# A change to a kernel

A Trainium2 kernel in Tile. Each change is traced through the code before it is run; then its result is given, and at the end why.

## The inputs

From the reference program:

~~~python
D_MODEL = 1024
BATCH = 1
SEQ = 512
DEPTH = 2
GRID_W = 64
CTX_LEN = 256
N_BRANCH = 3
N_MOD = 6
ATTN_HEADS = D_MODEL // 256
ATTN_HD = 64
ATTN_VD = 2 * ATTN_HD
ATTN_W = ATTN_HEADS * ATTN_VD
QBLOCK = 128
ROPE_BASE = 10000.0
ROPE_AXIS_DIM = ATTN_HD // 2
ROPE_FREQS = ROPE_AXIS_DIM // 2
LAMBDA_INIT_BASE = 0.8
LAMBDA_INIT_AMP = 0.6
LAMBDA_INIT_RATE = 0.3
POOL_WINDOWS = (2, 4, 8, 16)
POOL_GROUPS = len(POOL_WINDOWS)
POOL_W = D_MODEL // 2
POOL_GC = POOL_W // POOL_GROUPS
HYENA_W = D_MODEL // 2
HYENA_ORDER = 2
HYENA_SHORT = 3
HYENA_BANDS = 16
HYENA_EMB = 2 * HYENA_BANDS + 1
HYENA_FFN = 64
HYENA_FAST_DECAY = 0.3
HYENA_SLOW_DECAY = 1.5
HYENA_TARGET = 1e-2
FFN_HIDDEN = -(-(8 * D_MODEL) // (3 * 256)) * 256
Q0 = 0
K0 = Q0 + ATTN_W
V0 = K0 + ATTN_W
P0 = V0 + ATTN_W
H0 = P0 + POOL_W
G0 = H0 + (HYENA_ORDER + 1) * HYENA_W
IN_W = G0 + N_BRANCH * D_MODEL
EPS = 1e-6
kernel_name = 'hybrid_diffattn_pool_hyena_dit'
~~~

The reference program's inputs, by name, type and shape:

~~~text
x: float32 [1, 512, 1024]
c: float32 [1, 1024]
ctx: float32 [1, 256, 1024]
c_ctx: float32 [1024]
w_mod: float32 [2, 1024, 6144]
b_mod: float32 [2, 6144]
norm1_g: float32 [2, 1024]
norm2_g: float32 [2, 1024]
w_in: float32 [2, 1024, 6656]
lam_qk: float32 [2, 4, 64]
subln_g: float32 [2, 128]
w_attn_o: float32 [2, 512, 1024]
w_pool: float32 [2, 4, 128, 128]
pool_scale: float32 [2, 512]
w_pool_o: float32 [2, 512, 1024]
w_short: float32 [2, 3, 1536]
b_short: float32 [2, 1536]
hf_w1: float32 [2, 33, 64]
hf_b1: float32 [2, 64]
hf_freq1: float32 [2, 64]
hf_w2: float32 [2, 64, 64]
hf_b2: float32 [2, 64]
hf_freq2: float32 [2, 64]
hf_w3: float32 [2, 64, 2048]
hy_bias: float32 [2, 2, 512]
w_hy_o: float32 [2, 512, 1024]
w_out: float32 [2, 1024, 1024]
w_ffn_in: float32 [2, 1024, 5632]
w_ffn_out: float32 [2, 2816, 1024]
final_g: float32 [1024]
~~~

## The kernel

This version passes the check below. Parts that the changes do not touch are left out, as marked.

~~~python
import math
from contextlib import ExitStack
import numpy as np
import concourse.bass as bass
import concourse.tile as tile
from concourse import mybir
from concourse._compat import with_exitstack
F32 = mybir.dt.float32
F32R = mybir.dt.float32r
AF = mybir.ActivationFunctionType
ALU = mybir.AluOpType
AX = mybir.AxisListType
P = 128
D = 1024
L = 512
C = 256
T = L + C
KD = 8
FH = 22
HEADS = 4
EPS = 1e-6
WIN = (2, 4, 8, 16)
PADC = 8
MAGIC = 12582912.0
INV2PI = 0.15915494309189535
PI_LO = 3.1415925
# ... lines 27 to 30 left out
NCOL = 121
FFN_PARTS = ((6, 6, 5, 5), (8, 7, 7))
GF = (((1, 1, 0), (0, 1, 1)) * 3 + ((1, 1, 1), (1, 2, 2)), ((2, 1, 2), (2, 1, 2), (2, 1, 2), (2, 2, 2)))
GF0 = (2, 0)
def constants():
    f = np.float32
    c = {}
    c["ident"] = np.eye(P, dtype=f)
    w = 2.0 * np.pi * (np.arange(P) + 0.5) / 256.0
    s = np.arange(P)
    ang = s[:, None] * w[None, :]
    c["dft"] = np.stack([np.cos(ang), -np.sin(ang)], 1).astype(f)
    ang = w[:, None] * (s[None, :] + 128)
    c["idft"] = np.stack([np.cos(ang) / 128.0, -np.sin(ang) / 128.0], 1).astype(f)
    sg = np.where(s % 2 == 0, 1.0, -1.0)
# ... lines 46 to 63 left out
    for n, base in ((L, 0), (C, L)):
        t01 = np.linspace(0.0, 1.0, n, dtype=np.float64).astype(f)
        tr = np.arange(n, dtype=f)
        an = (f(2.0 * math.pi) * tr)[:, None] * bands[None, :] / f(n)
        zz = np.concatenate([t01[:, None], np.cos(an), np.sin(an)], -1).astype(f)
        ex = np.exp(-t01[:, None] * deltas[None, :]).astype(f)
        nb = n // P
        z[:, 0, base:base + n] = zz.T
# ... lines 72 to 74 left out
        for m in range(-nb, nb):
            if m >= 0:
                v = ex[128 * m:128 * (m + 1)]
            else:
                t = 128 * (-m) - np.arange(P)
                v = np.where((t < n)[:, None], ex[np.minimum(t, n - 1)], 0.0)
            i = m + nb
            dec[q0 + i // 2, :, i % 2, :] = v
# ... lines 83 to 86 left out
    for g, wd in enumerate(WIN):
        hf = wd // 2
        for i in range(hf):
            edge[g, 0, i] = wd / (i + hf)
            edge[g, 1, i] = wd / (2 * hf - i) if i else 1.0
    c["edge"] = np.broadcast_to(edge.reshape(1, 64), (P, 64)).copy()
    return c
def layouts(inp):
    d = {}
    x = np.concatenate([inp["x"][0], inp["ctx"][0]], 0)
    d["ht"] = np.ascontiguousarray(x.T).reshape(KD, P, T)
    d["cc"] = np.ascontiguousarray(np.stack([inp["c"][0], inp["c_ctx"]], -1).reshape(KD, P, 2).transpose(1, 0, 2))
    cols = np.empty((2, P, NCOL), np.float32)
    for l in range(2):
        for r, n in ((R_N1, "norm1_g"), (R_N2, "norm2_g"), (R_BM, "b_mod"), (R_SUB, "subln_g"),
                     (R_PS, "pool_scale"), (R_WS, "w_short"), (R_BS, "b_short")):
            v = inp[n][l].reshape(-1, P)
            cols[l, :, r:r + v.shape[0]] = v.T
        for i, n in enumerate(("hf_b1", "hf_freq1", "hf_b2", "hf_freq2")):
            cols[l, 0:64, R_HF + i] = inp[n][l]
            cols[l, 64:128, R_HF + i] = inp[n][l]
    d["cols"] = cols
    def tiles(w, n):
        k, m = w.shape[1] // P, w.shape[2] // n
        return np.ascontiguousarray(w.reshape(-1, k, P, m, n).transpose(0, 3, 2, 1, 4)).reshape(-1, m, P, k * n)
    d["w_mod_first"] = tiles(inp["w_mod"][0:1, :, 0:2 * D], P)
    d["w_in"] = tiles(inp["w_in"], P)
    d["w_out"] = tiles(inp["w_out"], P)
    d["w_ffn_in"] = tiles(inp["w_ffn_in"], P)
    d["w_ffn_out"] = tiles(inp["w_ffn_out"], P)
    for n in ("w_attn_o", "w_pool_o", "w_hy_o"):
        d[n] = tiles(inp[n], 2 * P)
    for n in ("w_mod", "lam_qk", "w_pool", "hf_w1", "hf_w2", "hf_w3", "hy_bias", "final_g"):
        d[n] = np.ascontiguousarray(inp[n])
    return d
@with_exitstack
def build(ctx: ExitStack, tc: tile.TileContext, io: dict, out: bass.AP, dbg=None):
    nc = tc.nc
    V, A, PE, SP, G = nc.vector, nc.scalar, nc.tensor, nc.sync, nc.gpsimd
    cst = ctx.enter_context(tc.tile_pool(name="cst", bufs=1))
    sm = ctx.enter_context(tc.tile_pool(name="sm", bufs=4))
    wp = ctx.enter_context(tc.tile_pool(name="wp", bufs=2))
    keep = ctx.enter_context(tc.tile_pool(name="keep", bufs=1))
    dr = ctx.enter_context(tc.tile_pool(name="dr", bufs=1, space=bass.MemoryType.DRAM))
    uid = [0]
    def nm(s):
        uid[0] += 1
        return f"{s}{uid[0]}"
    ph = {}
    def phase(name, **tags):
        st = ExitStack()
        ph["pool"] = st.enter_context(tc.tile_pool(name=name, bufs=1, reuse_waits="tile"))
        ph["tags"] = tags
        return st
    def PT(tag, n, shape, dt=F32):
        size, cnt = ph["tags"][tag]
        assert int(np.prod(shape[1:])) * 4 <= size, (tag, n, shape)
        return ph["pool"].tile(shape, dt, tag=tag, name=nm(n), bufs=cnt)
    def TA(n, dt=F32R, shape=None):
        return keep.tile(shape or [P, T], dt, tag="a", name=nm(n), bufs=16)
    def TH(n, dt=F32):
        return keep.tile([P, T], dt, tag="h", name=nm(n), bufs=8)
    def TP(n, dt=F32, shape=None):
        return PT("p", n, shape or [P, min(ph["tags"]["p"][0] // 4, T)], dt)
    def TB(n, dt=F32, shape=None):
        return PT("b", n, shape or [P, 512], dt)
    def FB(tag, n, dt=F32, shape=None):
        return PT(tag if tag in ph["tags"] else "b", n, shape or [P, 512], dt)
    def SM(n, w, bufs=4):
        return sm.tile([P, w], F32, tag=f"sm{w}x{bufs}", name=nm(n), bufs=bufs)
    def CT(n, shape, dt=F32):
        return cst.tile(shape, dt, tag=n, name=n)
    ps = {}
    def open_psum(layer):
        st = ExitStack()
        ps["pool"] = st.enter_context(tc.tile_pool(name=f"ps{layer}", bufs=4, space=bass.MemoryType.PSUM))
        ps["layer"] = layer
        return st
    def PX(n="x"):
        return ps["pool"].tile([P, 512], F32, tag="x", name=nm(n), bufs=4)
    LAT, CTX = (0, L), (L, C)
    HALF = ((0, 256), (256, 256))
    class Acc:
        def __init__(self, rng):
            self.rng = rng
            if ps["layer"] == 0:
                t = ps["pool"].tile([P, 1024], F32, tag="d", name=nm("d"), bufs=2)
                self.aps = [t[:, c:c + n] for c, n in rng]
                end = rng[-1][0] + rng[-1][1]
                self.whole = [(t[:, rng[0][0]:end], rng[0][0], end - rng[0][0])]
            else:
                t = ps["pool"].tile([P, 512], F32, tag="d", name=nm("d"), bufs=4)
                self.aps = [t[:, c:c + n] if c < L else PX("dx")[:, 0:n] for c, n in rng]
                self.whole = [(a, c, n) for a, (c, n) in zip(self.aps, rng)]
        def segs(self):
            return [(a, c, n) for a, (c, n) in zip(self.aps, self.rng)]
        def pieces(self):
            return self.whole
    def split_to(hi, lo, src):
        A.copy(hi, src)
        V.tensor_tensor(out=lo, in0=src, in1=hi.bitcast(F32), op=ALU.subtract)
    def units(src, K, mts, xs, rng, evict):
        per = 2 if K <= 4 else 1
        def step(m):
            n = K * per * P
            raw = wp.tile([P, 1024], F32, tag="wr", name=nm("wr"), bufs=3)
            SP.dma_start(out=raw[:, 0:n], in_=src(m))
            wh = wp.tile([P, 1024], F32R, tag="wh", name=nm("wh"), bufs=2)
            wl = wp.tile([P, 1024], F32R, tag="wl", name=nm("wl"), bufs=2)
# ... lines 196 to 198 left out
            for j in range(per):
                acc = Acc(rng)
                for k in range(K):
                    for pi, (w, xi) in enumerate(((wh, 0), (wh, 1), (wl, 0))):
                        c0 = (k * per + j) * P
                        for o, c, nn in acc.segs():
                            PE.matmul(o, w[:, c0:c0 + P], x[k][xi][:, c:c + nn],
                                      start=(k == 0 and pi == 0), stop=(k == K - 1 and pi == 2))
                evict(m + j, acc)
        return [lambda m=m: step(m) for m in mts]
    def rstd(src, n, inv_n, name):
        t = SM(name + "t", n)
        V.tensor_scalar(out=t[:], in0=src, scalar1=inv_n, scalar2=EPS, op0=ALU.mult, op1=ALU.add)
        s = SM(name + "s", n)
        A.activation(s[:], t[:], AF.Sqrt)
        r = SM(name + "r", n)
        V.reciprocal(r[:], s[:])
        q = SM(name + "q", n)
        V.tensor_tensor(out=q[:], in0=r[:], in1=r[:], op=ALU.mult)
        V.tensor_tensor(out=q[:], in0=q[:], in1=t[:], op=ALU.mult)
        V.tensor_scalar(out=q[:], in0=q[:], scalar1=-0.5, scalar2=1.5, op0=ALU.mult, op1=ALU.add)
        r2 = SM(name + "z", n)
        V.tensor_tensor(out=r2[:], in0=r[:], in1=q[:], op=ALU.mult)
        return r2
    def spread(r, j0, n):
        dg = TB("dg")
        for j in range(n):
            V.tensor_scalar(out=dg[:, j * P:(j + 1) * P], in0=ident[:], scalar1=r[:, j0 + j:j0 + j + 1],
                            scalar2=None, op0=ALU.mult)
        o = PX("sp")
        PE.matmul(o[:, 0:n * P], ones[:], dg[:, 0:n * P], start=True, stop=True)
        return o[:, 0:n * P]
    def sumsq_add(st, hk, c0, n):
        cs = slice(c0, c0 + n)
        if c0 not in st:
            st[c0] = keep.tile([P, L], F32, tag="ssq", name=nm("ssq"), bufs=2)
            A.activation(st[c0][:, 0:n], hk[:, cs], AF.Square)
        else:
            sq = TB("sq")
            A.activation(sq[:, 0:n], hk[:, cs], AF.Square)
            V.tensor_tensor(out=st[c0][:, 0:n], in0=st[c0][:, 0:n], in1=sq[:, 0:n], op=ALU.add)
    def stats(src, n):
        o = PX("st")
        for j in range(n):
            PE.matmul(o[:, j:j + 1], src[:, j * P:(j + 1) * P], ones[:, 0:1], start=True, stop=True)
        return o[:, 0:n]
    def norm_range(hs, st, rng, g, sh, a):
        c0, n = rng
        s = 0 if c0 < L else 1
        r = rstd(stats(st[c0], n // P), n // P, 1.0 / D, "n")
        b = spread(r, 0, n // P)
        cs = slice(c0, c0 + n)
        for k in range(KD):
            if len(a) <= k:
                a.append((TA("ah"), TA("al")))
            hi, lo = a[k]
            t = TB("nt")
            V.scalar_tensor_tensor(out=t[:, 0:n], in0=hs[k][:, cs], scalar=g[s][:, k:k + 1], in1=b,
                                   op0=ALU.mult, op1=ALU.mult)
            A.activation(hi[:, cs], t[:, 0:n], AF.Identity, bias=sh[s][:, k:k + 1])
            V.scalar_tensor_tensor(out=lo[:, cs], in0=t[:, 0:n], scalar=sh[s][:, k:k + 1],
                                   in1=hi[:, cs].bitcast(F32), op0=ALU.add, op1=ALU.subtract)
    cols = [CT(f"cols{l}", [P, NCOL]) for l in range(2)]
    mods = [CT(f"mod{l}", [P, 48, 2]) for l in range(2)]
    cact = CT("cact", [P, 8, 2])
    def first_norm(hs):
        o = PX("mo")
        ov = o[:, 0:16].rearrange("p (m v) -> p m v", v=2)
        acc = [[TB("ma") for _ in range(2)] for _ in range(2)]
        st, sp = {}, {}
        for i in range(8):
            hv = [TA("wm", F32, [P, 512]) for _ in range(2)]
            for h in range(2):
                SP.dma_start(out=hv[h][:], in_=io["w_mod_first"][0, 8 + i, :, h * 512:(h + 1) * 512])
            if i < 4:
                t = PT("y", "wm", [P, 1024])
            elif i < 7:
                t = wp.tile([P, 1024], F32, tag="wr", name=nm("wr"), bufs=3)
            else:
                t = PT("u", "wm", [P, 1024])
            SP.dma_start(out=t[:], in_=io["w_mod"][0][i * P:(i + 1) * P, 0:1024])
            if i < 4:
                for k in (2 * i, 2 * i + 1):
                    SP.dma_start(out=hs[k][:], in_=io["ht"][k])
            for k in range(8):
                PE.matmul(ov[:, i, :], hv[k // 4][:, (k % 4) * P:(k % 4 + 1) * P], cact[:, k, :],
                          start=(k == 0), stop=(k == 7))
            for v in range(2):
                for h in range(2):
                    src = t[:, h * 512:(h + 1) * 512]
                    if i == 0:
                        V.tensor_scalar(out=acc[v][h][:], in0=src, scalar1=cact[:, i, v:v + 1], scalar2=None,
                                        op0=ALU.mult)
                    else:
                        V.scalar_tensor_tensor(out=acc[v][h][:], in0=src, scalar=cact[:, i, v:v + 1],
                                               in1=acc[v][h][:], op0=ALU.mult, op1=ALU.add)
            if i < 4:
                for k in (2 * i, 2 * i + 1):
                    for c0, n in (LAT, CTX):
                        sumsq_add(st, hs[k], c0, n)
            elif i == 4:
                for c0, n in (LAT, CTX):
                    r = rstd(stats(st[c0], n // P), n // P, 1.0 / D, "n")
                    sp[c0] = spread(r, 0, n // P)
            elif i < 7:
                c0, n = (LAT, CTX)[i - 5]
                for k in range(8):
                    V.tensor_tensor(out=hs[k][:, c0:c0 + n], in0=hs[k][:, c0:c0 + n], in1=sp[c0], op=ALU.mult)
        for v in range(2):
            for m in range(8):
                PE.matmul(o[:, 16 + v * 8 + m:17 + v * 8 + m], acc[v][m // 4][:, (m % 4) * P:(m % 4 + 1) * P],
                          ones[:, 0:1], start=True, stop=True)
        for v in range(2):
            V.tensor_tensor(out=mods[0][:, 8:16, v], in0=ov[:, :, v], in1=cols[0][:, R_BM + 8:R_BM + 16],
                            op=ALU.add)
            V.tensor_tensor(out=mods[0][:, 0:8, v], in0=o[:, 16 + v * 8:24 + v * 8],
                            in1=cols[0][:, R_BM:R_BM + 8], op=ALU.add)
        g, sh = norm_cols(0, 0, 2)
        a = []
        for k in range(8):
            hi, lo = TA("ah"), TA("al")
            for s, (c0, n) in enumerate((LAT, CTX)):
                cs = slice(c0, c0 + n)
                A.activation(hi[:, cs], hs[k][:, cs], AF.Identity, scale=g[s][:, k:k + 1], bias=sh[s][:, k:k + 1])
                V.tensor_scalar(out=hs[k][:, cs], in0=hs[k][:, cs], scalar1=g[s][:, k:k + 1],
                                scalar2=sh[s][:, k:k + 1], op0=ALU.mult, op1=ALU.add)
                V.tensor_tensor(out=lo[:, cs], in0=hs[k][:, cs], in1=hi[:, cs].bitcast(F32), op=ALU.subtract)
            a.append((hi, lo))
        return a
    def mod_steps(l, n, nv):
        for hf in range(2):
            acc = [FB("fl", "ma") for _ in range(nv)]
            for k in range(8):
                raw = FB("fx", "mr")
                SP.dma_start(out=raw[:], in_=io["w_mod"][l][k * P:(k + 1) * P,
                                                           n * 1024 + hf * 512:n * 1024 + (hf + 1) * 512])
                for v in range(nv):
                    sc = cact[:, k, v:v + 1]
                    if k == 0:
                        V.tensor_scalar(out=acc[v][:], in0=raw[:], scalar1=sc, scalar2=None, op0=ALU.mult)
                    else:
                        V.scalar_tensor_tensor(out=acc[v][:], in0=raw[:], scalar=sc, in1=acc[v][:],
                                               op0=ALU.mult, op1=ALU.add)
                if k < 7:
                    yield False, nv
            o = PX("mo")
            for v in range(nv):
                for m in range(4):
# ... lines 347 to 349 left out
            for v in range(nv):
                V.tensor_tensor(out=mods[l][:, m0:m0 + 4, v], in0=o[:, v * 4:v * 4 + 4],
                                in1=cols[l][:, R_BM + m0:R_BM + m0 + 4], op=ALU.add)
            yield True, nv
    background = []
    whole = [True]
    def step():
        while background:
            try:
                whole[0], cost = next(background[0])
                return cost
            except StopIteration:
                background.pop(0)
        return None
    def pump(n=1):
        while n > 0:
            c = step()
            if c is None:
                return
            n -= c
    def settle():
        while not whole[0]:
            step()
    def finish(n=0):
        while len(background) > n and step() is not None:
            pass
    def norm_cols(l, which, nv):
# ... lines 377 to 379 left out
        for v in range(nv):
            t = CT(nm(f"g{l}{which}{v}"), [P, 8])
            V.scalar_tensor_tensor(out=t[:], in0=mods[l][:, sc * 8:sc * 8 + 8, v], scalar=1.0,
                                   in1=cols[l][:, r:r + 8], op0=ALU.add, op1=ALU.mult)
            s = CT(nm(f"s{l}{which}{v}"), [P, 8])
            V.tensor_copy(s[:], mods[l][:, (sc - 1) * 8:sc * 8, v])
            g.append(t)
            sh.append(s)
        return g, sh
    HY0 = dict(fm=(3072, 4), mh=(3072, 2), b=(2048, 10), y=(4096, 4), w=(4096, 1), u=(6144, 2),
               kl=(14336, 1), kc=(6144, 1))
    HY1 = dict(fm=(2048, 4), b=(2048, 13), y=(4096, 4), u=(6144, 2), kl=(14336, 2))
    psum = open_psum(0)
    pst = phase("hyena0", **HY0)
    SP.dma_start(out=cact[:], in_=io["cc"])
    SP.dma_start(out=cols[0][:], in_=io["cols"][0])
    ident = CT("ident", [P, P])
    SP.dma_start(out=ident[:], in_=io["ident"])
    ones = CT("ones", [P, P])
    V.memset(ones[:], 1.0)
    A.activation(cact[:], cact[:], AF.Silu)
    dfth, dftl, idfth, idftl = (CT(n, [P, 2, P], F32R) for n in ("dfth", "dftl", "idfth", "idftl"))
    idft = CT("idft", [P, 2, P])
    sgn = CT("sgn", [P, 2])
    def transforms():
        dft = TB("dftraw")
        SP.dma_start(out=dft[:, 0:256], in_=io["dft"].rearrange("p r f -> p (r f)"))
        SP.dma_start(out=idft[:], in_=io["idft"])
        SP.dma_start(out=sgn[:], in_=io["sgn"])
        split_to(dfth[:].rearrange("p r f -> p (r f)"), dftl[:].rearrange("p r f -> p (r f)"), dft[:, 0:256])
        split_to(idfth[:], idftl[:], idft[:])
    def sin_of(dst, src, b, f):
        w = src.shape[1]
        x, t = FB("fx", "sx")[:, 0:w], FB("fx", "sn")[:, 0:w]
        V.tensor_scalar(out=x, in0=src, scalar1=b, scalar2=f, op0=ALU.add, op1=ALU.mult)
        V.tensor_scalar(out=t, in0=x, scalar1=INV2PI, scalar2=MAGIC, op0=ALU.mult, op1=ALU.add)
        V.tensor_scalar(out=t, in0=t, scalar1=-MAGIC, scalar2=None, op0=ALU.add)
        for cc in (C1, C2, C3):
            V.scalar_tensor_tensor(out=x, in0=t, scalar=-cc, in1=x, op0=ALU.mult, op1=ALU.add)
        V.tensor_scalar(out=x, in0=x, scalar1=PI_LO, scalar2=-PI_LO, op0=ALU.min, op1=ALU.max)
        A.activation(dst, x, AF.Sin)
    def mlp_steps(l, res):
        W = T if l == 0 else L
        rng = [LAT, CTX] if l == 0 else [LAT]
        z = [FB("fx", "z", F32, [P, W]) if l else PT("fm", "z", [P, W]) for _ in range(2)]
        for d in range(2):
            SP.dma_start(out=z[d][0:33, 0:W], in_=io["zt"][:, d, 0:W])
        w12 = FB("fx", "w12", shape=[P, 2, 64])
        SP.dma_start(out=w12[0:33, 0, :], in_=io["hf_w1"][l])
        SP.dma_start(out=w12[0:64, 1, :], in_=io["hf_w2"][l])
        SP.dma_start(out=w12[64:128, 1, :], in_=io["hf_w2"][l])
        w3 = PT("w", "w3", [P, 2, 512])
        for d in range(2):
            SP.dma_start(out=w3[64 * d:64 * d + 64].rearrange("p o c -> p (o c)"),
                         in_=io["hf_w3"][l][:, d * 1024:(d + 1) * 1024])
        hh, hl = PT("mh", "fhh", [P, W], F32R), PT("mh", "fhl", [P, W], F32R)
        res.append((hh, hl, w3))
        cl = cols[l]
        def out():
            if l:
                return [(PX("ml")[:], 0, L)]
            return Acc(rng).segs()
        h = z
        for i in range(2):
            acc = out()
            for d in range(2):
                rs = slice(64 * d, 64 * d + 64)
                ks = rs if i else slice(0, 33)
                for o, c0, nn in acc:
                    PE.matmul(o[rs, :], w12[ks, i, :], h[d][ks, c0:c0 + nn], start=True, stop=True)
            hn = FB("fx", "fh", F32, [P, W]) if l else PT("fm", "fh", [P, W])
            for o, c0, nn in acc:
                sin_of(hn[:, c0:c0 + nn], o, cl[:, R_HF + 2 * i:R_HF + 1 + 2 * i],
                       cl[:, R_HF + 1 + 2 * i:R_HF + 2 + 2 * i])
            h = [hn, hn]
            yield False, 5
        split_to(hh[:, 0:W], hl[:, 0:W], h[0][:, 0:W])
        yield False, 1
    def w3_cols(mlp, cg):
        w = FB("fl", "w3s", F32R, [P, 2, 2, P])
        src = mlp[2][:, :, cg * P:(cg + 1) * P]
        A.copy(w[:, 0], src)
        V.tensor_tensor(out=w[:, 1], in0=src, in1=w[:, 0].bitcast(F32), op=ALU.subtract)
        return w
    def filter_steps(l, mlp, cg, lat, rinv, seg_out):
        hh, hl, _ = mlp
        w3 = w3_cols(mlp, cg)
        nb = 4 if lat else 2
        base = 0 if lat else L
        q0 = 0 if lat else 4
        cc = slice(cg * P, cg * P + P)
        acc = FB("fl", "fa", shape=[P, 2, 2, P])
        af = acc[:].rearrange("p b o c -> p (b o c)")
        pairs = [-4, -2, 2, 0] if lat else [-2, 0]
        G = {}
        def seg(dl, cur, cb, pr, pb):
            K, done = seg_out(dl + nb - 1)
            for r in range(2):
                V.scalar_tensor_tensor(
                    out=K[:, :, r, :],
                    in0=cur[1 - r][:, cb * 256:cb * 256 + 256].rearrange("p (o c) -> p o c", o=2),
                    scalar=sgn[:, r:r + 1],
                    in1=pr[r][:, pb * 256:pb * 256 + 256].rearrange("p (o c) -> p o c", o=2),
                    op0=ALU.mult, op1=ALU.add)
            done()
        brow = FB("fl", "brow", shape=[1, 2, 256])
        SP.dma_start(out=brow[:, 0, :].rearrange("q (o c) -> q o c", o=2), in_=io["hy_bias"][l:l + 1, :, cc])
        for n, p in enumerate(pairs):
            o = PX("fg")
            for b in range(2):
                m = p + b
                if m >= 0:
                    rows, c0 = slice(0, 64), base + 128 * m
                else:
                    rows, c0 = slice(64, 128), base + 128 * (-m - 1)
                ov = o[:, b * 256:b * 256 + 256]
                PE.matmul(ov, hh[rows, c0:c0 + P], w3[rows, 0], start=True, stop=False)
                PE.matmul(ov, hh[rows, c0:c0 + P], w3[rows, 1], start=False, stop=False)
                PE.matmul(ov, hl[rows, c0:c0 + P], w3[rows, 0], start=False, stop=True)
            dc = FB("fx", "dec", shape=[P, 2, P])
            SP.dma_start(out=dc[:], in_=io["dec"][q0 + (p + nb) // 2, cg])
# ... lines 501 to 512 left out
            split_to(gh[:], gl[:], gf)
            yield False, 2
            if p == 0:
                o = PX("fn")
                for b in range(2):
                    PE.matmul(o[0:1, 0:256], ones[:, 0:1], acc[:, b].rearrange("p o c -> p (o c)"),
                              start=(b == 0), stop=(b == 1))
                V.tensor_tensor(out=brow[:, 1, :], in0=o[0:1, 0:256], in1=brow[:, 0, :], op=ALU.mult)
                o = PX("fc")
                for oo in range(2):
                    for b in range(2):
                        PE.matmul(o[:, oo:oo + 1], acc[:, b, oo, :], ones[:, 0:1], start=(b == 0), stop=(b == 1))
                V.reciprocal(rinv, o[:, 0:2])
            re, im = PX("gre"), PX("gim")
            for o, r in ((re, 0), (im, 1)):
                PE.matmul(o[:], dfth[:, r, :], gh[:], start=True, stop=False)
                PE.matmul(o[:], dfth[:, r, :], gl[:], start=False, stop=False)
                if r == 0 and p == 0:
                    PE.matmul(o[:, 0:256], ones[0:1, :], brow[:, 1, :], start=False, stop=False)
                PE.matmul(o[:], dftl[:, r, :], gh[:], start=False, stop=True)
            sre, sim = FB("fg", "sre"), FB("fg", "sim")
            A.copy(sre[:], re[:])
            A.copy(sim[:], im[:])
            G[p] = (sre, sim)
            if p > -nb and p <= 0:
                seg(p, (re, im), 0, G[p - 2], 1)
            seg(p + 1, (re, im), 1, G[p], 0)
            if lat and p == 0:
                seg(2, G[2], 0, G[0], 1)
            yield False, 2
    def spectra(l, mlp, cg, lat):
        rinv = SM("rinv", 2, bufs=8)
        K = PT("kl" if lat else "kc", "K", [P, 7 if lat else 3, 2, 2, P])
        for _ in filter_steps(l, mlp, cg, lat, rinv[:], lambda i: (K[:, i], lambda: None)):
            pass
        return K, rinv
    rinv1 = CT("rinv1", [P, 4, 2])
    ksp = dr.tile([4, P, 7, 512], F32, name="ksp")
    def spectra_steps():
        res = []
        yield from mlp_steps(1, res)
        def place(cg, i):
            t = FB("fx", "K", F32, [P, 2, 2, P])
            return t, lambda: SP.dma_start(out=ksp[cg, :, i, :], in_=t[:].rearrange("p o r c -> p (o r c)"))
        for cg in range(4):
            yield from filter_steps(1, res[0], cg, True, rinv1[:, cg, :], lambda i, cg=cg: place(cg, i))
        yield True, 0
    def forward(vh, vl, nb):
        u = PT("u", "U", [P, 3, nb, P])
        w = nb * P
        for r in range(2):
            o = PX("ur")
            PE.matmul(o[:, 0:w], dfth[:, r, :], vh[:, 0:w], start=True, stop=False)
            PE.matmul(o[:, 0:w], dfth[:, r, :], vl[:, 0:w], start=False, stop=False)
            PE.matmul(o[:, 0:w], dftl[:, r, :], vh[:, 0:w], start=False, stop=True)
            A.copy(u[:, 1 + r].rearrange("p b c -> p (b c)"), o[:, 0:w])
            if r == 1:
                A.activation(u[:, 0].rearrange("p b c -> p (b c)"), o[:, 0:w], AF.Copy, scale=-1.0)
        return u
    def spectral(K, oo, U, nb):
        y = PT("y", "Y", [P, nb, 2, P])
        for j in range(nb):
            i0 = nb - 1 - j
            for r in range(2):
# ... lines 577 to 581 left out
                else:
                    t = PT("y", "T", [P, nb, 2, P])
                    V.tensor_tensor(out=t[:], in0=ub, in1=kb, op=ALU.mult)
                    V.tensor_tensor(out=y[:], in0=y[:], in1=t[:], op=ALU.add)
        return y
    class Conv:
        def __init__(self, l, mlp, cg, lat):
            self.l, self.mlp, self.cg, self.lat = l, mlp, cg, lat
            self.nb = 4 if lat else 2
            self.w = self.nb * P
            self.base = 0 if lat else L
            self.ready = False
        def filt(self):
            if not self.ready:
                if self.l:
                    self.K, self.rinv = PT("kl", "K", [P, 7, 2, 2, P]), rinv1[:, self.cg, :]
                    SP.dma_start(out=self.K[:].rearrange("p i o r c -> p (i o r c)"),
                                 in_=ksp[self.cg].rearrange("p i f -> p (i f)"))
                else:
                    self.K, self.rinv = spectra(self.l, self.mlp[0], self.cg, self.lat)
                self.ready = True
# ... lines 603 to 617 left out
        def first(self):
            self.y = spectral(self.K, 0, self.U, self.nb)
# ... lines 620 to 634 left out
        def second(self):
            nb, w = self.nb, self.w
            ds = slice(self.base, self.base + w)
            y = spectral(self.K, 1, self.U, nb)
            o = PX("yo")
            for i in range(nb):
                for r in range(2):
                    PE.matmul(o[:, i * P:(i + 1) * P], y[:, i, r, :], idft[:, r, :], start=(r == 0), stop=(r == 1))
            V.scalar_tensor_tensor(out=self.x2[:, ds], in0=o[:, 0:w], scalar=self.rinv[:, 1:2],
                                   in1=self.x2[:, ds], op0=ALU.mult, op1=ALU.mult)
    swap = list(range(16, 32)) + list(range(0, 16))
    def layer(l, a, hs, pst, prepare):
        last = l == 1
        cx = not last
        W = T if cx else L
        cl = cols[l]
        rng = [LAT, CTX] if cx else [LAT]
# ... lines 652 to 654 left out
        mlp = []
        convs = [Conv(l, mlp, cg, lat) for cg in range(4) for lat in streams]
        if l:
            hsp = dr.tile([KD, P, T], F32, name=f"hsp{l}")
# ... lines 659 to 662 left out
        ysp = dr.tile([4, P, T], F32, name=f"ysp{l}")
        gsp = dr.tile([24, P, T], F32, name=f"gsp{l}")
        def gate(mt, acc):
            g = TP("gt") if "p" in ph["tags"] else TH("gt")
            for o, c0, nn in acc.pieces():
                A.activation(g[:, c0:c0 + nn], o, AF.Sigmoid)
            SP.dma_start(out=gsp[mt - 28, :, 0:W], in_=g[:, 0:W])
        gates = units(win, 8, range(28, 52), a, rng, gate)
        def fill(n):
            for _ in range(n):
                if gates:
                    gates.pop(0)()
        fm = {}
        def short(mt, acc):
            j = mt - 16
            y = TH("x2") if j >= 8 else PT("fm", "fm", [P, W])
            for o, c0, nn in acc.pieces():
                A.activation(y[:, c0:c0 + nn], o, AF.Identity, scale=cl[:, R_WS + 12 + j:R_WS + 13 + j],
                             bias=cl[:, R_BS + j:R_BS + j + 1])
            for tap, (a0, b0) in ((0, (1, 0)), (24, (0, 1))):
                for o, c0, nn in acc.segs():
                    V.scalar_tensor_tensor(out=y[:, c0 + a0:c0 + nn - b0], in0=o[:, b0:nn - a0],
                                           scalar=cl[:, R_WS + tap + j:R_WS + tap + j + 1],
                                           in1=y[:, c0 + a0:c0 + nn - b0], op0=ALU.mult, op1=ALU.add)
            fm[j] = y
        def hin(cg):
            for u in units(win, 8, [16 + cg, 20 + cg, 24 + cg], a, rng, short):
                u()
# ... lines 691 to 740 left out
        def vtok(mt, acc):
            hi, lo = PT("kv", "vth", [P, T], F32R), PT("kv", "vtl", [P, T], F32R)
            for v, c0, n in acc.segs():
                vf = TB("vf")
                A.copy(vf[:, 0:n], v)
                o = PX("vtp")
                for j in range(n // P):
                    PE.transpose(o[:, j * P:(j + 1) * P], vf[:, j * P:(j + 1) * P], ident[:])
                split_to(hi[:, c0:c0 + n], lo[:, c0:c0 + n], o[:, 0:n])
            qkv[mt % 4]["v"] = (hi, lo)
        def qkv_units(h):
            return (units(win, 8, [8 + h], a, [LAT, CTX], vtok) + units(win, 8, [4 + h], a, [LAT, CTX], roped)
                    + units(win, 8, [h], a, rng, roped))
# ... lines 754 to 817 left out
        def sub_stats(ot):
            o = PX("st")
            for c0, n in rng:
                sq = TB("osq")
                A.activation(sq[:, 0:n], ot[:, c0:c0 + n], AF.Square)
                for j in range(n // P):
                    PE.matmul(o[:, c0 // P + j:c0 // P + j + 1], sq[:, j * P:(j + 1) * P], ones[:, 0:1],
                              start=True, stop=True)
            return rstd(o[:, 0:W // P], W // P, 1.0 / P, "o")
        def sub_norm(ot, r):
            for c0, n in rng:
                b = spread(r, c0 // P, n // P)
                cs = slice(c0, c0 + n)
                V.scalar_tensor_tensor(out=ot[:, cs], in0=ot[:, cs], scalar=subg[:, l:l + 1], in1=b,
                                       op0=ALU.mult, op1=ALU.mult)
        LP = PADC + L + PADC
        PB = LP + C + PADC
        mixed = []
        def pool(mt, acc):
            g = mt - 12
            u, n1, n2 = (PT("pp", "pu", [P, PB if cx else LP]) for _ in range(3))
# ... lines 839 to 883 left out
            def fill(n=1):
                for _ in range(n):
                    if dense:
                        dense.pop(0)()
            def rest(n):
                while left and left[0][0] <= n:
                    left.pop(0)[1]()
# ... lines 891 to 915 left out
        def split_all(ts):
            res = []
            for t in ts:
                hi, lo = TP("sh", F32R), TP("sl", F32R)
                split_to(hi[:, 0:W], lo[:, 0:W], t[:, 0:W])
                res.append((hi, lo))
            return res
        mg = {}
        if cx:
            for n in (2, 3, 4):
                background.append(mod_steps(0, n, 2))
        def gated(i, acc):
            g = TP("gl")
            SP.dma_start(out=g[:, 0:W], in_=gsp[i, :, 0:W])
            for o, c0, nn in acc.pieces():
                V.tensor_tensor(out=g[:, c0:c0 + nn], in0=o, in1=g[:, c0:c0 + nn], op=ALU.mult)
            return g
        def ev_p(d, acc):
            mg[d] = gated(8 + d, acc)
        def ev_a(d, acc):
            g = gated(d, acc)
            V.tensor_tensor(out=mg[d][:, 0:W], in0=mg[d][:, 0:W], in1=g[:, 0:W], op=ALU.add)
        ms = {}
        def ev_y(d, acc):
            g = gated(16 + d, acc)
            V.tensor_tensor(out=g[:, 0:W], in0=mg[d][:, 0:W], in1=g[:, 0:W], op=ALU.add)
            hi, lo = TA("gh"), TA("gl2")
            split_to(hi[:, 0:W], lo[:, 0:W], g[:, 0:W])
            ms[d] = (hi, lo)
        def branch(name, ts, ev):
            xs = split_all(ts)
            for u in units(lambda m: io[name][l, m // 2], 4, range(0, 8, 2), xs, rng, ev):
                u()
                pump(2)
# ... lines 950 to 952 left out
        for j in range(4):
            t = TH("yl")
            SP.dma_start(out=t[:, 0:W], in_=ysp[j, :, 0:W])
            yl.append(t)
        branch("w_hy_o", yl, ev_y)
        if cx:
            finish(2)
            settle()
        pst.close()
        pst = (phase("ffn0", p=(4 * T, 15), b=(2048, 4), mh=(2048, 2), w=(4096, 1), fl=(2048, 3), fg=(2048, 6),
                     fx=(2048, 7)) if cx else phase("ffn1", p=(2048, 32), b=(2048, 12)))
        h2 = {}
        st2 = {}
        def ev_out(d, acc):
            for o, c0, nn in acc.segs():
                if d not in h2:
                    h2[d] = TH("h")
                    SP.dma_start(out=h2[d][:, 0:W], in_=hsp[d, :, 0:W])
                cs = slice(c0, c0 + nn)
                s = 0 if c0 < L else 1
                V.scalar_tensor_tensor(out=h2[d][:, cs], in0=o, scalar=mods[l][:, 16 + d, s:s + 1],
                                       in1=h2[d][:, cs], op0=ALU.mult, op1=ALU.add)
                sumsq_add(st2, h2[d], c0, nn)
        a = []
        nxt = []
        for r in cuts:
# ... lines 979 to 984 left out
            norm_range([h2[d] for d in range(8)], st2, r, g2, s2, a)
        hs = [h2[d] for d in range(8)]
        if cx:
            background.append(mod_steps(0, 5, 2))
            for n in range(6):
                background.append(mod_steps(1, n, 2 if n < 2 else 1))
            background.append(spectra_steps())
        f0 = 0
        st3 = {}
        sg, hid = {}, {}
        def ev_gate(f, acc):
            if f not in sg:
                sg[f] = TP("si")
            for o, c0, nn in acc.pieces():
                A.activation(sg[f][:, c0:c0 + nn], o, AF.Silu)
        def ev_up(mt, acc):
            f = mt - FH
            if f not in hid:
                hid[f] = (TP("hh", F32R), TP("hl", F32R))
            hi, lo = hid[f]
            for o, c0, nn in acc.pieces():
                cs = slice(c0, c0 + nn)
                V.tensor_tensor(out=sg[f][:, cs], in0=o, in1=sg[f][:, cs], op=ALU.mult)
                split_to(hi[:, cs], lo[:, cs], sg[f][:, cs])
        def ffn_in(f, r, n=3):
            wsrc = lambda m: io["w_ffn_in"][l, m]
            for u in units(wsrc, 8, [f], a, r, ev_gate) + units(wsrc, 8, [FH + f], a, r, ev_up):
                u()
                pump(n)
        for pi, n in enumerate(FFN_PARTS[l]):
# ... lines 1015 to 1021 left out
            for f in fs:
                ffn_in(f, rng)
            def ev_h(d, acc):
                for o, c0, nn in acc.segs():
                    cs = slice(c0, c0 + nn)
                    s = 0 if c0 < L else 1
                    V.scalar_tensor_tensor(out=hs[d][:, cs], in0=o, scalar=mods[l][:, 40 + d, s:s + 1],
                                           in1=hs[d][:, cs], op0=ALU.mult, op1=ALU.add)
                    if final:
                        sumsq_add(st3, hs[d], c0, nn)
            for r in ([[c] for c in cuts] if final else [rng]):
                for u in units(lambda m: io["w_ffn_out"][l, m][:, f0 * P:(f0 + n) * P], n, range(8),
                               [hid[f] for f in range(f0, f0 + n)], r, ev_h):
                    u()
                    pump(3)
                if final and last:
                    finish_out(hs, st3, r[0])
                elif final and r[0] == LAT:
                    norm_range(hs, st3, LAT, *norm_cols(1, 0, 2), nxt)
            f0 += n
        finish()
        pst.close()
        return hs, st3, nxt
    gb = []
    def finish_out(hs, st, r):
        c0, n = r
        if not gb:
            for i in range(2):
                gb.append(TB("gb"))
                SP.dma_start(out=gb[i][:], in_=io["final_g"][i * 512:(i + 1) * 512].partition_broadcast(P))
        rr = rstd(stats(st[c0], n // P), n // P, 1.0 / D, "f")
        for j in range(n // P):
            for hf in range(2):
                o = PX("fo")
                for k in range(4):
                    PE.transpose(o[:, k * P:(k + 1) * P], hs[hf * 4 + k][:, c0 + j * P:c0 + (j + 1) * P], ident[:])
                t = TB("fo")
                V.scalar_tensor_tensor(out=t[:], in0=o[:], scalar=rr[:, j:j + 1],
                                       in1=gb[hf][:], op0=ALU.mult, op1=ALU.mult)
                SP.dma_start(out=out[0, c0 + j * P:c0 + (j + 1) * P, hf * 512:(hf + 1) * 512], in_=t[:])
    hs = [TH("h") for _ in range(KD)]
    a0 = first_norm(hs)
    def first_filters(mlp):
        for _ in mlp_steps(0, mlp):
            pass
        transforms()
    edge = CT("edge", [P, 4, 2, 8])
    SP.dma_start(out=edge[:], in_=io["edge"].rearrange("p (g s i) -> p g s i", g=4, s=2))
    SP.dma_start(out=cols[1][:], in_=io["cols"][1])
    lrow = TB("lrow", shape=[1, 2, 4, 64])
    SP.dma_start(out=lrow[:], in_=io["lam_qk"].rearrange("(o l) q d -> o l q d", o=1))
    lam_p = TB("lamp", shape=[1, 4, 64])
    lr = lrow[:].rearrange("o l (a b) d -> o (l a) b d", b=2)
    V.tensor_tensor(out=lam_p[:], in0=lr[:, :, 0, :], in1=lr[:, :, 1, :], op=ALU.mult)
    lam_s = CT("lams", [1, 8])
    V.tensor_reduce(out=lam_s[:, 0:4], in_=lam_p[:], axis=AX.X, op=ALU.add)
    A.activation(lam_s[:, 4:8], lam_s[:, 0:4], AF.Exp)
    lam_init = [0.8 - 0.6 * math.exp(-0.3 * l) for l in range(2)]
    lam_d = CT("lamd", [1, 2])
    for l in range(2):
        V.tensor_tensor(out=lam_d[:, l:l + 1], in0=lam_s[:, 4 + 2 * l:5 + 2 * l],
                        in1=lam_s[:, 5 + 2 * l:6 + 2 * l], op=ALU.subtract)
        V.tensor_scalar(out=lam_d[:, l:l + 1], in0=lam_d[:, l:l + 1], scalar1=lam_init[l], scalar2=-1.0,
                        op0=ALU.add, op1=ALU.mult)
    o = PX("lm")
    PE.matmul(o[:, 0:2], ones[0:1, :], lam_d[:], start=True, stop=True)
    nlam = CT("nlam", [P, 2])
    V.tensor_copy(nlam[:], o[:, 0:2])
    subg = CT("subg", [P, 2])
    for l in range(2):
        V.tensor_scalar(out=subg[:, l:l + 1], in0=cols[l][:, R_SUB:R_SUB + 1],
                        scalar1=1.0 - lam_init[l], scalar2=None, op0=ALU.mult)
    hs, st, a1 = layer(0, a0, hs, pst, first_filters)
    psum.close()
    psum = open_psum(1)
    pst = phase("hyena1", **HY1)
    g1, s1 = norm_cols(1, 0, 2)
    norm_range(hs, st, CTX, g1, s1, a1)
    layer(1, a1, hs, pst, lambda mlp: None)
    psum.close()
_OUT = (1, L, D)
def kernel(**inputs):
    import concourse.bacc as bacc
    from concourse.bass_utils import run_bass_kernel_spmd
    nc = bacc.Bacc("TRN2", target_bir_lowering=False, num_devices=1)
    arrays, io = {}, {}
    data = layouts({n: np.asarray(a) for n, a in inputs.items()})
    data.update(constants())
    for n, a in data.items():
        arrays[f"in_{n}_dram"] = a
        io[n] = nc.dram_tensor(f"in_{n}_dram", a.shape, mybir.dt.from_np(a.dtype), kind="ExternalInput").ap()
    out = nc.dram_tensor("out_0_dram", _OUT, F32, kind="ExternalOutput").ap()
    with tile.TileContext(nc) as tc:
        build(tc, io, out)
    r = run_bass_kernel_spmd(nc, [arrays], core_ids=[0])
    return r.results[0]["out_0_dram"]
~~~

## The check

Each version is built for the chip and then run in the instruction-level simulator with its race detector on. The run must end, and the outputs must be finite and agree with the reference within bounds. A version can fail by a data race, a semaphore race, a deadlock, NaN or inf, wrong values, a read of memory that it has not written, or a refusal by the build. The simulator fills memory that was never written with NaN and refuses most reads of bytes that still belong to an earlier tile. Tile gives a tile its slot at its first write; tiles of one tag take their slots in the order in which the code first writes them, while other ready work may be reordered; a deadlock over slots is found when the kernel is built.

## Change 1, to the kernel above

~~~diff
--- before.py
+++ after.py
@@ -116,7 +116,7 @@
     d["w_ffn_out"] = tiles(inp["w_ffn_out"], P)
     for n in ("w_attn_o", "w_pool_o", "w_hy_o"):
         d[n] = tiles(inp[n], 2 * P)
-    for n in ("w_mod", "lam_qk", "w_pool", "hf_w1", "hf_w2", "hf_w3", "hy_bias", "final_g"):
+    for n in ("x", "ctx", "w_mod", "lam_qk", "w_pool", "hf_w1", "hf_w2", "hf_w3", "hy_bias", "final_g"):
         d[n] = np.ascontiguousarray(inp[n])
     return d
 @with_exitstack
@@ -261,49 +261,59 @@
     cols = [CT(f"cols{l}", [P, NCOL]) for l in range(2)]
     mods = [CT(f"mod{l}", [P, 48, 2]) for l in range(2)]
     cact = CT("cact", [P, 8, 2])
-    def first_norm(hs):
+    def first_norm(hs, more):
         o = PX("mo")
         ov = o[:, 0:16].rearrange("p (m v) -> p m v", v=2)
         acc = [[TB("ma") for _ in range(2)] for _ in range(2)]
-        st, sp = {}, {}
+        big = PT("kl", "xt", [P, 3, 1024])
+        xt = [big[:, i] for i in range(3)] + [PT("u", "xt", [P, 1024])[:] for _ in range(2)]
+        xt.append(PT("kc", "xt", [P, 1024])[:])
+        ss = SM("ss", 6)
         for i in range(8):
+            if i < 3:
+                for j in (2 * i, 2 * i + 1):
+                    src = io["x"][0, j * P:(j + 1) * P] if j < 4 else io["ctx"][0, (j - 4) * P:(j - 3) * P]
+                    SP.dma_start(out=xt[j], in_=src)
             hv = [TA("wm", F32, [P, 512]) for _ in range(2)]
             for h in range(2):
                 SP.dma_start(out=hv[h][:], in_=io["w_mod_first"][0, 8 + i, :, h * 512:(h + 1) * 512])
-            if i < 4:
-                t = PT("y", "wm", [P, 1024])
-            elif i < 7:
-                t = wp.tile([P, 1024], F32, tag="wr", name=nm("wr"), bufs=3)
+            src = io["w_mod"][0][i * P:(i + 1) * P, 0:1024]
+            if i < 7:
+                t = PT("y", "wm", [P, 1024]) if i < 4 else wp.tile([P, 1024], F32, tag="wr", name=nm("wr"), bufs=3)
+                SP.dma_start(out=t[:], in_=src)
+                rows = [t[:, 0:512], t[:, 512:1024]]
             else:
-                t = PT("u", "wm", [P, 1024])
-            SP.dma_start(out=t[:], in_=io["w_mod"][0][i * P:(i + 1) * P, 0:1024])
-            if i < 4:
-                for k in (2 * i, 2 * i + 1):
-                    SP.dma_start(out=hs[k][:], in_=io["ht"][k])
+                rows = [PT("mh", "wm", [P, 512])[:] for _ in range(2)]
+                for h in range(2):
+                    SP.dma_start(out=rows[h], in_=src[:, h * 512:(h + 1) * 512])
             for k in range(8):
                 PE.matmul(ov[:, i, :], hv[k // 4][:, (k % 4) * P:(k % 4 + 1) * P], cact[:, k, :],
                           start=(k == 0), stop=(k == 7))
             for v in range(2):
                 for h in range(2):
-                    src = t[:, h * 512:(h + 1) * 512]
                     if i == 0:
-                        V.tensor_scalar(out=acc[v][h][:], in0=src, scalar1=cact[:, i, v:v + 1], scalar2=None,
+                        V.tensor_scalar(out=acc[v][h][:], in0=rows[h], scalar1=cact[:, i, v:v + 1], scalar2=None,
                                         op0=ALU.mult)
                     else:
-                        V.scalar_tensor_tensor(out=acc[v][h][:], in0=src, scalar=cact[:, i, v:v + 1],
+                        V.scalar_tensor_tensor(out=acc[v][h][:], in0=rows[h], scalar=cact[:, i, v:v + 1],
                                                in1=acc[v][h][:], op0=ALU.mult, op1=ALU.add)
-            if i < 4:
-                for k in (2 * i, 2 * i + 1):
-                    for c0, n in (LAT, CTX):
-                        sumsq_add(st, hs[k], c0, n)
-            elif i == 4:
-                for c0, n in (LAT, CTX):
-                    r = rstd(stats(st[c0], n // P), n // P, 1.0 / D, "n")
-                    sp[c0] = spread(r, 0, n // P)
-            elif i < 7:
-                c0, n = (LAT, CTX)[i - 5]
+            if i < 3:
+                for j in (2 * i, 2 * i + 1):
+                    sq = ps["pool"].tile([P, 1024], F32, tag="d", name=nm("d"), bufs=2)
+                    A.activation(sq[:], xt[j], AF.Square, accum_out=ss[:, j:j + 1])
+            if i == 2:
+                r = rstd(ss[:], 6, 1.0 / D, "n")
+                for j in range(6):
+                    V.tensor_scalar(out=xt[j], in0=xt[j], scalar1=r[:, j:j + 1], scalar2=None, op0=ALU.mult)
                 for k in range(8):
-                    V.tensor_tensor(out=hs[k][:, c0:c0 + n], in0=hs[k][:, c0:c0 + n], in1=sp[c0], op=ALU.mult)
+                    tp = Acc([LAT, CTX])
+                    for j in range(6):
+                        ap, c0, _ = tp.segs()[j // 4]
+                        PE.transpose(ap[:, j * P - c0:(j + 1) * P - c0], xt[j][:, k * P:(k + 1) * P], ident[:])
+                    for ap, c0, n in tp.pieces():
+                        A.copy(hs[k][:, c0:c0 + n], ap)
+            if i in (3, 5):
+                next(more)
         for v in range(2):
             for m in range(8):
                 PE.matmul(o[:, 16 + v * 8 + m:17 + v * 8 + m], acc[v][m // 4][:, (m % 4) * P:(m % 4 + 1) * P],
@@ -432,16 +442,11 @@
         for d in range(2):
             SP.dma_start(out=w3[64 * d:64 * d + 64].rearrange("p o c -> p (o c)"),
                          in_=io["hf_w3"][l][:, d * 1024:(d + 1) * 1024])
-        hh, hl = PT("mh", "fhh", [P, W], F32R), PT("mh", "fhl", [P, W], F32R)
-        res.append((hh, hl, w3))
         cl = cols[l]
-        def out():
-            if l:
-                return [(PX("ml")[:], 0, L)]
-            return Acc(rng).segs()
+        yield False, 0
         h = z
         for i in range(2):
-            acc = out()
+            acc = [(PX("ml")[:, 0:n], c0, n) for c0, n in rng]
             for d in range(2):
                 rs = slice(64 * d, 64 * d + 64)
                 ks = rs if i else slice(0, 33)
@@ -453,6 +458,8 @@
                        cl[:, R_HF + 1 + 2 * i:R_HF + 2 + 2 * i])
             h = [hn, hn]
             yield False, 5
+        hh, hl = PT("mh", "fhh", [P, W], F32R), PT("mh", "fhl", [P, W], F32R)
+        res.append((hh, hl, w3))
         split_to(hh[:, 0:W], hl[:, 0:W], h[0][:, 0:W])
         yield False, 1
     def w3_cols(mlp, cg):
@@ -1059,12 +1066,16 @@
                 V.scalar_tensor_tensor(out=t[:], in0=o[:], scalar=rr[:, j:j + 1],
                                        in1=gb[hf][:], op0=ALU.mult, op1=ALU.mult)
                 SP.dma_start(out=out[0, c0 + j * P:c0 + (j + 1) * P, hf * 512:(hf + 1) * 512], in_=t[:])
+    res = []
+    mlp0 = mlp_steps(0, res)
+    next(mlp0)
     hs = [TH("h") for _ in range(KD)]
-    a0 = first_norm(hs)
+    a0 = first_norm(hs, mlp0)
+    transforms()
     def first_filters(mlp):
-        for _ in mlp_steps(0, mlp):
+        for _ in mlp0:
             pass
-        transforms()
+        mlp.extend(res)
     edge = CT("edge", [P, 4, 2, 8])
     SP.dma_start(out=edge[:], in_=io["edge"].rearrange("p (g s i) -> p g s i", g=4, s=2))
     SP.dma_start(out=cols[1][:], in_=io["cols"][1])
~~~

### Trace

1. The diff, hunk by hunk.
   - `layouts`: "x" and "ctx" become DRAM inputs; `d["ht"]` stays.
   - `first_norm`: token-major x goes into tags `kl`, `u`, `kc`. Sums of squares use `accum_out` into `ss` (tag `sm6x4`) with scratch in PSUM tag `d`. Rows are scaled, then transposed on PE into `d` and copied to `hs`. Trip 7 loads into two `mh` tiles. `next(more)` runs at i = 3 and 5.
   - `mlp_steps`: a new `yield False, 0` after the loads; PSUM moves from `Acc` to `PX`; `hh`/`hl` are allocated after the loop.
   - Bottom: `mlp0` is made and advanced once before `first_norm`. `transforms()` follows `first_norm`. `first_filters` drains `mlp0` and extends `mlp`.

2. Tile sizes against `HY0`.
   - `big` is 3 × 1024 × 4 = 12288 bytes, under 14336, with one slot.
   - Two `u` tiles take 4096 of 6144 bytes, with two slots. `kc` takes 4096 of 6144, with one slot.
   - The `mh` rows take 2048 of 3072, with two slots.
   - No tag or bufs count grows. `sub_stats` already calls `rstd` with W // P = 6, so `sm6x4` already exists.

3. Who writes `xt` before it is read?
   - Trip 0 loads j = 0, 1 (x rows 0 to 255) into `big[:, 0]` and `big[:, 1]`.
   - Trip 1 loads j = 2, 3 into `big[:, 2]` and the first `u` tile.
   - Trip 2 loads j = 4, 5 from ctx rows 0 to 255 into the second `u` tile and `kc`.
   - The Square of j sits in the same trip, after its DMA, and each activation reads 1024 written columns. The arrays come from `inp["x"]` and `inp["ctx"]` under the names `io` uses. This closes.

4. Is the Square legal? Output `sq` is [P, 1024] fp32 in PSUM, two banks, within the 4K free limit for ScalarE. The Trainium skill, on ScalarE activation tables, says SBUF or PSUM operands and the accumulator output work with any function. Input and `accum_out` are SBUF. The sum along the free dimension is one token's sum over 1024 features, the quantity that `1.0 / D` scales. The scratch is never read, so its release needs only the write.

5. Can `sm6x4` run out, with four slots for `ss`, `t`, `s`, `r`, `q`, `r2`? The first four fill it. `ss` is last read by the first `tensor_scalar`, so `q` can take its slot. `t` is last read by `q = q * t`, before `r2` is written, so `r2` has a slot. All six `ss` columns are written before `rstd(ss[:], 6, ...)` at i = 2.

6. Scaling and transposition.
   - Row p of `xt[j]` is token 128j + p, so scalar `r[:, j:j+1]` is that token's factor. The old code broadcast the same factor along columns.
   - For j = 0, c0 = 0 and the output is columns 0:128. For j = 3 it is 384:512. For j = 4, `segs()[1]` gives c0 = 512, so columns 0:128 of the second view; j = 5 gives 128:256.
   - The d tile holds 512 + 256 columns: the latent part fills bank one and the context part starts bank two, so no transpose crosses a bank.
   - Input is `xt[j][:, k*P:(k+1)*P]`, [128 tokens, 128 features], fp32 with fp32 output. All 768 columns are written before `pieces()` gives one 768-wide view to `A.copy`.
   - The later ScalarE and VectorE instructions scale and bias `hs[k]` as before.

7. Tag `d`: six scratch tiles and then eight `Acc` tiles share two slots. Each scratch frees after its activation, each `Acc` after its copy. Writes by ACT and then PE to a reused bank are ordered by the tile release. For `has_written`, nothing accumulates; each transpose writes its own columns, so a cleared bit loses no data.

8. Generator trips.
   - The first `next(mlp0)` loads `z`, `w12`, `w3` and stops at the new yield. It reads nothing missing: `cols[0]` was loaded earlier.
   - At i = 3 the i = 0 layer of the MLP runs; at i = 5 the second runs. Draining in `first_filters` allocates `hh`, `hl`, appends to `res` and splits.
   - `mlp.extend(res)` mutates the list that each `Conv` holds, so `self.mlp[0]` is the same triple. The call of `prepare` is in left-out lines, but the old function filled the same list at that same call.

9. PSUM tag `x` with four slots: `mo` is held throughout, then two `ml` tiles at i = 3 and two at i = 5. The fifth tile needs one of the first pair, which `sin_of` has already read without needing anything later. `sp` and `stats` no longer occupy this tag here. The MLP views are [128, 512] and [128, 256], and both halves `o[rs, :]` are written before `sin_of` reads all partitions. In layer 1 `rng = [LAT]` gives one 512-wide view, as before.

10. Tag `b`, ten slots: could the held tiles block? `w12` and four `ma` make 5, plus four `sin_of` tiles, making 9. The second MLP layer needs four more, after `w12` and the first-layer temporaries have had their last reads. Slots come from a free pool, so finished temporaries serve while `ma` stays held. No wait reaches a later `ma` read.

11. Other tags.
    - `fm`: two `z` and two `fh` fill four slots; `z` and the first `fh` are dead after their matmuls, leaving one held until the split, at which earlier code had the same tiles live.
    - `mh`: trip 7's rows are read by VectorE before `hh` and `hl` take the slots; those writes come later in the code.
    - `kl`, `kc`, `u`: the x tiles end at the transposes, before any `K` or `U`.
    - `w` holds only `w3`.

12. Background accounting in layer 1. Cost 0 leaves `n` unchanged in `pump`, which calls the generator again and proceeds; 0 is not None, so `finish` does not stop on it. `spectra_steps` reads `res[0]` only after `yield from` ends, so the later append is safe.

13. `transforms()` needs `dfth`, `idft`, `sgn` and a `b` tile, all defined earlier; its products are read only by filters in `layer`, so moving it earlier breaks no read. `ident` and `ones` are written before `first_norm` is called. The residual uses `hsp`; its layer-0 definition is left out, and `ht` still exists unchanged.

14. Weighing: no step leaves a fault. The riskiest new access is the 768-column copy of transposed x from PSUM into `hs`; the line `PE.transpose(ap[:, j * P - c0:(j + 1) * P - c0], ...)` over j = 0 to 5 covers exactly those columns. The version is forecast to pass; what remains is the unseen placing of `prepare`.

Verdict before the run: it passes the check (chance of passing: 88 in 100).

### Result

The version passed the check.

## Why change 1 passed

A near version deadlocked:

~~~text
DeadlockException: Deadlock detected!
Tile sq26_144 (needed by I-145, InstActivation from kernel.py::303) is waiting for a slot of tag 'w' of pool 'hyena0' (bufs=1); all of that tag's slots are held by w34_103.
Tile wh116_672 (needed by I-674, InstTensorCopy from kernel.py::186) is waiting for a slot of tag 'wh' of pool 'wp' (bufs=2); all of that tag's slots are held by wh106_550, wh111_611.
Tile wr171_971 (needed by I-972, InstDMACopy from kernel.py::193) is waiting for a slot of tag 'wr' of pool 'wp' (bufs=3); all of that tag's slots are held by wr115_670, wr148_818, wr153_876.
[cut]
~~~

From that version to this one:

~~~diff
--- before.py
+++ after.py
@@ -300,5 +300,5 @@
             if i < 3:
                 for j in (2 * i, 2 * i + 1):
-                    sq = PT("w", "sq", [P, 1024])
+                    sq = ps["pool"].tile([P, 1024], F32, tag="d", name=nm("d"), bufs=2)
                     A.activation(sq[:], xt[j], AF.Square, accum_out=ss[:, j:j + 1])
             if i == 2:
~~~

The easiest place to break was the scratch of the six Square activations. Their full outputs are never read; only `accum_out=ss[:, j:j + 1]` is. `next(mlp0)` runs before `first_norm`, so `w3 = PT("w", "w3", [P, 2, 512])` already holds tag `w`, which `HY0` gives one slot, `w=(4096, 1)`. `w3` stays live until the last `w3_cols` read inside `layer`.

The near version put the scratch there, `sq = PT("w", "sq", [P, 1024])`. Its message names exactly that: `sq26_144` waits for tag `w`, held by `w34_103`. The cycle closes, likely, through printed lines. `ss` feeds `r`, `r` scales `xt`, and the transposes read `xt`; until then `big` holds the only `kl` slot that the first latent `K` needs, and `a0` is unfinished, so the weight matmuls wait. The `wh` and `wr` waits in the message look like that backlog.

The passing line takes `ps["pool"].tile([P, 1024], F32, tag="d", ..., bufs=2)`. Nobody holds `d` for long there: each scratch tile is released after its activation, and each later `Acc` after its `A.copy`. The rule, that a tile waits for a slot until an earlier holder is released, comes from the check's text and the message.

On a chip. No chip run of this version is shown, and a pass in the simulator leaves that open.

The trace in hindsight. The forecast was right. Step 7 decided it, with step 11's "`w` holds only `w3`"; neither says how long `w3` lives, and step 14 ranked the 768-column copy first although the near run shows the scratch's tag was the sharper risk.

Step 13 is false in "its products are read only by filters in `layer`": `forward` also reads `dfth` and `dftl`, and `Conv.second` reads `idft`. Those reads still come after `transforms()`, so its conclusion stands.

Step 12's "in layer 1" is loose: `spectra_steps()` is queued under `if cx`, so that generator is pumped and finished during layer 0's `ffn0` phase, for layer 1's filters; what it says of cost 0 holds.

Steps 8 and 14 leaned on left-out lines for the call of `prepare`, and step 13 for the layer-0 `hsp`; the pass settles both for the simulator.

To carry over. When a generator's loads are moved ahead of another block, check each one-slot tag they take: scratch in that block must not use a tag whose holder is released only by work that depends on the block.
